# A change to a kernel

A Trainium2 kernel in raw Bass. Each change is traced through the code before it is run; then its result is given, and at the end why.

## The inputs

From the reference program:

~~~python
D_MODEL = 1024
BATCH = 1
SEQ = 256
DEPTH = 2
GRID_W = 64
CTX_LEN = 256
EPS = 1e-6
N_BRANCH = 4
BRANCH_W = 512
POOL_GROUPS = 4
POOL_GC = BRANCH_W // POOL_GROUPS
POOL_WINDOWS = (2, 4, 8, 16)
DIFF_HEADS = 4
DIFF_DH = 64
DIFF_DV = BRANCH_W // DIFF_HEADS
DIFF_QBLOCK = 128
ROPE_BASE = 10000.0
SGU_GROUPS = 4
SGU_GC = BRANCH_W // SGU_GROUPS
SGU_CHUNK = 128
NA_HEADS = 8
NA_DH = BRANCH_W // NA_HEADS
NA_WIN_R = 8
NA_WIN_C = 16
N_EXPERTS = 16
EC_CAPACITY = 2
D_EXPERT = 1024
COL_SIZES = (
    DIFF_HEADS * 2 * DIFF_DH,
    BRANCH_W,
    BRANCH_W,
    BRANCH_W,
    DIFF_HEADS * 2 * DIFF_DH,
    BRANCH_W,
    BRANCH_W,
    BRANCH_W,
    BRANCH_W,
    N_BRANCH * D_MODEL,
)
KV_COLS = sum(COL_SIZES[:4])
IN_COLS = sum(COL_SIZES)
kernel_name = "hybrid_gated_branch_dit_block"
_drawn_inputs = setup_inputs
def setup_inputs(seed: int = 0) -> dict:
    key = jax.random.key(seed)
    ks = jax.random.split(key, 24)
    nrm = lambda k, shape, s: jax.random.normal(k, shape, jnp.float32) * s
    D, L, E, F = D_MODEL, DEPTH, N_EXPERTS, D_EXPERT
    return {
        'x': nrm(ks[0], (BATCH, SEQ, D), 1.0),
        'c': nrm(ks[1], (BATCH, D), 1.0),
        'ctx': nrm(ks[2], (BATCH, CTX_LEN, D), 1.0),
        'c_ctx': nrm(ks[3], (D,), 1.0),
        'w_mod': nrm(ks[4], (L, D, 6 * D), 0.5 * D ** -0.5),
        'b_mod': nrm(ks[5], (L, 6 * D), 0.02),
        'norm1_g': 1.0 + nrm(ks[6], (L, D), 0.02),
        'norm2_g': 1.0 + nrm(ks[7], (L, D), 0.02),
        'w_in': nrm(ks[8], (L, D, IN_COLS), D ** -0.5),
        'pool_w': nrm(ks[9], (L, POOL_GROUPS, POOL_GC, POOL_GC), POOL_GC ** -0.5),
        'pool_scale': 1.0 + nrm(ks[10], (L, BRANCH_W), 0.1),
        'diff_lambda': nrm(ks[11], (L, 4, DIFF_DH), 0.1),
        'diff_subln_g': 1.0 + nrm(ks[12], (L, DIFF_DV), 0.02),
        'sgu_norm_g': 1.0 + nrm(ks[13], (L, BRANCH_W), 0.02),
        'sgu_w': nrm(ks[14], (L, SGU_GROUPS, SGU_CHUNK, SGU_CHUNK), SGU_CHUNK ** -0.5),
        'sgu_b': 1.0 + nrm(ks[15], (L, SGU_GROUPS, SGU_CHUNK), 0.1),
        'na_rpb': nrm(ks[16], (L, NA_HEADS, 2 * NA_WIN_R - 1, 2 * NA_WIN_C - 1), 0.1),
        'w_br': nrm(ks[17], (L, N_BRANCH, BRANCH_W, D), BRANCH_W ** -0.5),
        'w_out': nrm(ks[18], (L, D, D), D ** -0.5),
        'router_w': nrm(ks[19], (L, D, E), D ** -0.5),
        'moe_w1': nrm(ks[20], (L, E, D, F), D ** -0.5),
        'moe_w3': nrm(ks[21], (L, E, D, F), D ** -0.5),
        'moe_w2': nrm(ks[22], (L, E, F, D), F ** -0.5),
        'final_g': 1.0 + nrm(ks[23], (D,), 0.02),
    }
def setup_inputs(seed=0):
    import zlib
    import numpy as np
    out = dict(_drawn_inputs(seed))
    spreads = {}
    factors = {'norm1_g': 5.33,
     'norm2_g': 5.848,
     'diff_lambda': 3.451,
     'diff_subln_g': 8.0,
     'sgu_norm_g': 8.0,
     'sgu_b': 3.22,
     'na_rpb': 8.0,
     'final_g': 2.908}
    for name, (base, spread) in spreads.items():
        noise = np.random.default_rng([zlib.crc32(name.encode()), seed]).standard_normal(out[name].shape)
        drawn = base * np.exp(spread * noise) if base else spread * noise
        out[name] = __import__('jax').numpy.asarray(drawn.astype(out[name].dtype))
    for name, factor in factors.items():
        out[name] = (out[name] * factor).astype(out[name].dtype)
    return out
~~~

## The kernel

This version passes the check below. Parts that the changes do not touch are left out, as marked.

~~~python
import math
from contextlib import ExitStack
import numpy as np
import concourse.bass as bass
from concourse import mybir
D = 1024
T = 256
L = 2
GRID_W = 64
NBR = 4
E = 16
CAP = 2 * T // E
# ... lines 13 to 16 left out
KD = D // 128
MQ = 256
PQ = D // MQ
NEG = -1.0e30
NSLOT = 6
ESLOT = 12
EXTRA = NSLOT // 2
GROUPS = [("su", "f", 3584), ("sv", "t", 4096), ("pz", "f", 3072), ("dk", "f", 0), ("dv", "t", 512),
          ("nk", "f", 1024), ("nv", "t", 1536), ("dq", "f", 2048), ("nq", "f", 2560)]
KV = ("dk", "dv", "nk", "nv")
# ... lines 27 to 31 left out
MERGE_ORDER = (0, 2, 1, 3)
C_ID, C_FLIP, C_PERM = 0, 128, 256
# ... lines 34 to 41 stand in the diff
P_ALL = 1929
S_N1, S_N2, S_C, S_B = 0, 16, 32, 48
S_ALL = S_B + 4 * KD * L
def shape_constants():
    c = np.zeros((128, C_ALL), np.float32)
    p = np.arange(128)
    c[:, C_ID:C_ID + 128] = np.eye(128)
    c[:, C_FLIP:C_FLIP + 128] = np.eye(128)[::-1]
    c[p ^ 16, C_PERM + p] = 1.0
    nf = 16
    inv = (10000.0 ** (-np.arange(nf, dtype=np.float32) / nf)).astype(np.float32)
    t = np.arange(T)
    pos = np.stack([(t // GRID_W), (t % GRID_W)]).astype(np.float32)
    f = p % 64
    ang = pos[f // 32] * inv[f % 16][:, None]
    c[:, C_COS:C_COS + T] = np.cos(ang.astype(np.float32))
    c[:, C_SIN:C_SIN + T] = np.sin(ang.astype(np.float32)) * np.where(f % 32 < 16, -1.0, 1.0)[:, None]
    c[:, C_TRI:C_TRI + 128] = p[:, None] <= p[None, :]
    c[:, C_ONE:C_ONE + 128] = 1.0
    c[:, C_IOTA:C_IOTA + CAP] = 1.0 + np.arange(CAP)
    col = 63 - p % 64
    start = np.clip(col - NA_C // 2, 0, GRID_W - NA_C)
# ... lines 64 to 73 stand in the diff
        c[:, C_CNT + g * 16 + 8:C_CNT + g * 16 + 16] = 1.0 / n[-8:].astype(np.float32)
    return c
class Signal:
    def __init__(self, sem, per_layer):
        self.sem, self.per_layer = sem, per_layer
    def at(self, layer, count):
        return self.sem, sum(self.per_layer[:layer]) + count
def streams(l):
    return 2 if l < L - 1 else 1
# ... lines 83 to 89 left out
def w_units(l):
    units, later, nw, na, nt = [], [], 0, 0, 0
    for i, (name, kind, col) in enumerate(GROUPS):
        wide = name in KV or streams(l) == 2
        tiles = 4 if wide else 2
        for ch in range(4):
# ... lines 96 to 101 left out
                units.append(dict(kind="part", name=name, ch=ch, q=q, banks=[(nw + m) % 4 for m in range(tiles)]))
# ... lines 103 to 121 left out
    return u["kind"] == "w" or (u["kind"] == "part" and u["ch"] < 3) or (u["kind"] == "tile" and u["last"])
# ... lines 123 to 127 left out
def tr_units(l):
# ... lines 129 to 137 left out
                units.append(dict(kind="p", b=i - 1, a=1, by="dve", slot=i))
    for t, u in enumerate(units):
# ... lines 140 to 147 stand in the diff
    half, slots = NBR * KD // 2, attention_slots(l)
    steps = []
    for n in range(2 * half):
        u = dict(n=n, p=n // KD, v=n % KD, att=[], mod=[])
# ... lines 152 to 159 stand in the diff
    mods = [("mod", m) for m in u["mod"]]
    events = [("gates", 0)] + mods[:-1] + [("gates", 1)] + mods[-1:] + [("proj", None)]
    n, k, order = len(u["att"]), len(events), []
    for i, e in enumerate(events):
# ... lines 164 to 168 left out
def build(nc, A, out):
# ... lines 170 to 174 left out
    ctx = ExitStack()
    with ctx:
        def sb(name, shape, dt=f32, where=ctx):
            return where.enter_context(nc.sbuf_tensor(name, shape, dt))
        def signal(name, *per_layer):
            return Signal(ctx.enter_context(nc.semaphore(name)), list(per_layer))
        def counter(name):
            return ctx.enter_context(nc.semaphore(name))
        ring = sb("ring", [128, NSLOT, 1024])
        x = sb("x", [128, 4, D])
        with ExitStack() as rounded:
            arena_r = sb("arena_r", [128, 8, 2048], f32r, rounded)
            nab_r = sb("nab_r", [128, 8 * 6 * GRID_W], f32r, rounded)
        arena = sb("arena", [128, 8, 2048])
        nab_all = sb("nab", [128, 8 * 6 * GRID_W])
# ... lines 190 to 196 stand in the diff
        modp = sb("modp", [128, 2, MQ])
        modA = sb("modA", [128, 2, 2, KD])
        modB = sb("modB", [128, 2, 2, KD])
# ... lines 200 to 215 left out
        PS = ctx.enter_context(nc.psum_tensor("PS", [128, 8, 512], f32))
# ... lines 217 to 233 left out
        g1b = unit_of(6).rearrange("p (a b) -> p a b", a=2)
        htmp = unit_of(6).rearrange("p (a b) -> p a b", a=4)
        g2r = unit_of(7)[:, 0:D]
# ... lines 237 to 259 left out
        half = small[:, 12:16]
# ... lines 261 to 271 left out
        at = work[:, 4:6, :]
# ... lines 273 to 275 left out
        NT = [2 * streams(l) for l in range(L)]
# ... lines 277 to 280 left out
        extra_loaded = [counter(f"extra_loaded{i}") for i in range(EXTRA)]
        extra_used = counter("extra_used")
        consts_loaded = counter("consts_loaded")
# ... lines 284 to 304 stand in the diff
        xn_ready = signal("xn_ready", *NN)
        xt_ready = signal("xt_ready", 8, 8)
# ... lines 307 to 328 left out
        BL = [attention_blocks(l) for l in range(L)]
        NB = [len(b) for b in BL]
# ... lines 331 to 338 left out
        pv = signal("pv", *NB)
# ... lines 340 to 417 left out
        items, item_at = [], {}
        def item(kind, l, idx, release):
            item_at[kind, l, idx] = (len(items) % NSLOT, len(items) // NSLOT)
            items.append((kind, l, idx, release))
        def branch_items(n):
# ... lines 423 to 443 stand in the diff
                item("chunk", l, NW + NM + k, w_lo.at(l, NW + NM + k + 1))
        def mod_of(l, n):
            if l == 0:
                if n < MOD0:
                    return 0, n
                n -= MOD0
            first, second = mod_steps(l)
            return (first + second)[n]
        block = ctx.enter_context(nc.Block())
        def tr_banks(l):
            if l == 0:
                return [(s, kp) for s in range(2) for kp in range(4)]
            return [(s, kp) for kp in range(4) for s in range(2)]
        def mod_pairs(l):
# ... lines 458 to 464 stand in the diff
            return 2 * NT[l] - 4
# ... lines 466 to 474 left out
        def _(sync):
            w_mod_v = A["w_mod"].rearrange("l (k p) n -> l p k n", p=128)
# ... lines 477 to 481 left out
            def load_items(lo, hi):
                for n in range(lo, hi):
                    kind, l, idx, _ = items[n]
                    if n >= NSLOT:
# ... lines 486 to 495 stand in the diff
                        dst = dst[:, 0:512].rearrange("p (k n) -> p k n", k=4)
                    elif idx < NW:
                        _, form, c = GROUPS[idx // 4]
                        ch = idx % 4
                        if form == "f":
                            src = w_in_v[l, :, :, c + ch * 128:c + (ch + 1) * 128]
                            dst = dst.rearrange("p (k n) -> p k n", k=KD)
                        else:
                            src = w_in_v[l, :, 2 * ch:2 * ch + 2, c:c + 512]
                            dst = dst.rearrange("p (k n) -> p k n", k=2)
                    elif idx < NW + NM:
                        n_ = idx - NW
                        c = GATE_COL + MERGE_ORDER[n_ // KD] * D + (n_ % KD) * 128
                        src = w_in_v[l, :, :, c:c + 128]
                        dst = dst.rearrange("p (k n) -> p k n", k=KD)
# ... lines 511 to 519 stand in the diff
            at_item = 4
            for l in range(L):
                end = max(n for n, it in enumerate(items) if it[1] == l) + 1
                load_items(at_item, end)
                at_item = end
                G = GE[l]
                def load_pack(i, first):
                    n = 0
                    for w in experts:
                        for j in range(4):
                            for g in range(G):
                                src = w[l, ds(i * (G * 4) + (g * 4 + j), 1), :, :].rearrange("k p n -> p (k n)")
                                extra, s, turn = e_place(n, first)
                                if extra is not None:
                                    if extra == 0:
                                        for m in range(end - NSLOT, end):
                                            sync.wait_ge(*items[m][3])
# ... lines 537 to 547 left out
            sync.wait_ge(e_freed[1], L * (e_uses[1] + 1))
            sync.dma_start(fin_gain, A["final_g"]).then_inc(consts_loaded, 16)
            out_v = out.rearrange("o (m p) d -> p (o m) d", p=128)
            for m in range(2):
                sync.wait_ge(fin_act, m + 1)
                sync.wait_ge(fin_dve, m + 1)
                sync.dma_start(out_v[:, m, :], fin_out[:, m * D:(m + 1) * D]).then_inc(out_stored, 16)
            sync.wait_ge(out_stored, 32)
        @block.tensor
        def _(pe):
            def mm(o, a, b, first, last):
                return nc.tensor.matmul(o, a, b, start=first, stop=last)
            def take(key):
                slot, use = item_at[key]
                pe.wait_ge(loaded[slot], 16 * (use + 1))
                return ring[:, slot, :]
            def three(o, wh, wl, ah, al, first, last, weights_move):
                if weights_move:
                    mm(o, ah, wh, first, False)
                    mm(o, ah, wl, False, False)
                    return mm(o, al, wh, False, last)
# ... lines 569 to 625 stand in the diff
                    for kk in range(2):
                        for j in range(2):
                            k = 2 * kp + kk
# ... lines 629 to 644 stand in the diff
                tok = NS * T
                transposes(l, tr_banks(l)[4 if l == 0 else 0:])
# ... lines 647 to 653 left out
                    if u["kind"] == "tile":
# ... lines 655 to 776 left out
                done = MOD0 if l == 0 else 0
                for u in MERGE[l]:
                    n, j, v = u["n"], NW + u["n"], u["v"]
                    for what, arg in unit_events(u):
# ... lines 781 to 807 left out
                            i.then_inc(projs.sem, 1)
# ... lines 809 to 819 stand in the diff
                    pe.sem_inc(e_freed[s], 1)
                def output(k, m):
                    j = NW + NM + k
                    for n in range(2):
# ... lines 824 to 830 left out
                        elif k < KD - 2 and m == NT[l] - 1 and n == 1:
                            i.then_inc(chunk_sum.sem, 1)
# ... lines 833 to 840 stand in the diff
                pe.wait_ge(*m_lo.at(l, KD - 1))
# ... lines 842 to 909 left out
                G, R = GE[l], CAP * NS
                W = G * CAP
# ... lines 912 to 1005 left out
                combine(NP[l] - 1)
# ... lines 1007 to 1013 stand in the diff
            def high(l, j):
# ... lines 1015 to 1020 left out
                nc.scalar.activation(wr[:, j % 2, 0, :], ring[:, slot, :], ACT.Copy).then_inc(w_hi.sem, 1)
# ... lines 1022 to 1031 left out
            def modulate(l):
                act.wait_ge(*mod_ready.at(*MODULATED[l]))
                pairs = mod_pairs(l)
                def part_high(t):
# ... lines 1036 to 1039 left out
                    s, kp, _ = pairs[t]
# ... lines 1041 to 1043 left out
                for t in range(0, len(pairs), 2):
                    s, kp, turned = pairs[t]
# ... lines 1046 to 1060 left out
            for l in range(L):
                NS = streams(l)
# ... lines 1063 to 1084 left out
                    if u["kind"] == "tile":
# ... lines 1086 to 1102 left out
                def attention(i_):
                    for u in tr:
                        if u["slot"] == i_ and u["kind"] == "o":
                            _, s, qt, _ = blocks[4 * u["g"]]
                            act.wait_ge(*tr_made.at(l, u["t"] + 1))
                            act.wait_ge(*lam_ready.at(l, 1))
                            nc.scalar.activation(region["dq"][:, :, s * T + qt * 128:s * T + (qt + 1) * 128],
                                                 PS[:, 2 + u["t"] % 2, :].rearrange("p (a b) -> p a b", a=4),
                                                 ACT.Copy, scale=subg).then_inc(at_act.sem, 1)
# ... lines 1112 to 1123 left out
                    for u in tr:
                        if u["slot"] == i_ and u["by"] == "act" and u["kind"] == "p":
# ... lines 1126 to 1129 left out
                            if readers:
                                act.wait_ge(*pv.at(l, readers[-1] + 1))
                            nc.scalar.activation(at[:, u["t"] % 2, 0:nkt * 128], PS[:, 2 + u["t"] % 2, 0:nkt * 128],
                                                 ACT.Copy).then_inc(at_act.sem, 1)
                    g = (i_ - 5) // 4
                    if (i_ - 5) % 4 == 0 and 0 <= g < NG[l] and blocks[4 * g][0] == "diff":
                        act.wait_ge(*pv.at(l, 4 * g + 4))
# ... lines 1137 to 1139 left out
                    elif (i_ - 5) % 4 == 0 and 0 <= g < NG[l]:
                        _, s, qt, _ = blocks[4 * g]
                        act.wait_ge(*pv.at(l, 4 * g + 4))
# ... lines 1143 to 1158 stand in the diff
                    act.wait_ge(*at_act.at(l, tr_n["act"]))
                    act.wait_ge(*o_norm.at(l, NG[l]))
                    nc.scalar.activation(br_hi_of[b][:, k, 0:tok], branches[:, b, k, 0:tok], ACT.Copy)\
                        .then_inc(branch_hi.sem, 1)
                def projection_high(n):
# ... lines 1164 to 1169 left out
                    nc.scalar.activation(wbr[:, n % 2, 0, :], ring[:, slot, 0:512], ACT.Copy).then_inc(wbr_hi.sem, 1)
                for u in MERGE[l]:
# ... lines 1172 to 1185 left out
                            high(l, NW + n + 2)
                    if n >= HALF:
# ... lines 1188 to 1199 stand in the diff
                if l == 0:
                    act.wait_ge(*m_lo.at(l, KD))
                    act.dma_start(x[:, 0:2, :], A["x"].rearrange("o (m p) d -> p (o m) d", p=128)).then_inc(x_back, 16)
                    act.dma_start(x[:, 2:4, :], A["ctx"].rearrange("o (m p) d -> p (o m) d", p=128)).then_inc(x_back, 16)
                for k in range(2, KD):
                    high(l, NW + NM + k)
                def turned_copy(m):
                    act.wait_ge(*turned_x.at(l, 2 * m + 1))
                    nc.scalar.activation(xT[:, m, 0:512], PS[:, 2 * m, :], ACT.Copy).then_inc(turned_act.sem, 1)
                for m in range(NT[l]):
# ... lines 1210 to 1212 left out
                    if m == max(1, NT[l] - 2):
                        act.wait_ge(*shift_logits.at(l, 1))
                        rows = 32 * NT[l]
# ... lines 1216 to 1218 left out
                nc.scalar.activation(rconst[:, 0:NT[l], :], PS[:, 0, 0:rows].rearrange("p (m e) -> p m e", e=2 * E),
                                     ACT.Copy).then_inc(shift_copied.sem, 1)
# ... lines 1221 to 1260 left out
        def _(pool):
# ... lines 1262 to 1267 left out
            def load_bias(l):
                for h in range(8):
                    for r in range(2):
                        start = ((l * 8 + h) * RPB_R + (RPB_R // 2 - 3)) * RPB_C + RPB_C * r + RPB_C // 2 - 63
                        src = bass.AP(tensor=rpb_v.tensor, offset=rpb_v.offset + start,
# ... lines 1273 to 1275 left out
            def inverse_root(sq, mean, root, n, scale, ready):
                step(pool.tensor_scalar(mean[:, 0:n], sq, scale, EPS, ALU.mult, ALU.add))
                pool.tensor_tensor(root[:, 0:n], mean[:, 0:n], half[:, 0:n], ALU.pow).then_inc(ready, 1)
            def norm_roots(nn, n_streams):
                for s in range(n_streams):
                    pool.wait_ge(*sq_done.at(nn, 2 * s + 2))
                    c = slice(2 * s, 2 * s + 2)
                    inverse_root(ss[:, c], ms[:, c], rstd[:, c], 2, 1.0 / D, rstd_done.sem)
            pool.memset(cond[:, :, :], 0.0).then_inc(cond_ready, 1)
            pool.memset(half, -0.5).then_inc(half_ready, 1)
            pool.memset(rwm[:, :, KD * E:], 0.0).then_inc(half_ready, 1)
            pool.wait_ge(half_ready, 2)
            for l in range(L):
                NS = streams(l)
                tok = NS * T
# ... lines 1291 to 1296 stand in the diff
                load_bias(l)
                pool.wait_ge(*v_stats.at(l, 1))
                inverse_root(vmv[:, 0:2 * NS, 1], vms, vrstd, 2 * NS, 1.0, v_rstd.sem)
# ... lines 1300 to 1306 stand in the diff
                for g, w in enumerate(POOL_W):
                    z = region["pz"][:, g, 0:tok].rearrange("p (s t) -> p s t", s=NS)
# ... lines 1309 to 1327 left out
                pool.tensor_tensor(tb, tb, cst[:, C_MASK:C_MASK + GRID_W].unsqueeze(1).broadcast_to([128, 48, GRID_W]),
                                   ALU.add).then_inc(bias_masked.sem, 1)
# ... lines 1330 to 1332 left out
                for c in range(pool_adds(l)):
# ... lines 1334 to 1336 left out
                    pool.tensor_tensor(xs_, xs_, mix_tmp(c), ALU.add).then_inc(mix_x.sem, 1)
                norm_roots(2 * l + 1, NS)
            for m in range(2):
                pool.wait_ge(*sq_done.at(4, m + 1))
                inverse_root(ss[:, m:m + 1], ms[:, m:m + 1], rstd[:, m:m + 1], 1, 1.0 / D, rstd_done.sem)
        @block.vector
        def _(dve):
# ... lines 1344 to 1348 left out
            def low(l, j):
                if j >= NC_ALL:
                    return
                slot, _ = item_at["chunk", l, j]
                dve.wait_ge(*w_hi.at(l, j + 1))
# ... lines 1354 to 1361 stand in the diff
                g0 = (S_N1 if norm == 0 else S_N2) + KD * ml
                shift, scale = (stay[:, b:b + KD].unsqueeze(1).broadcast_to([128, 2, KD])
                                for b in (S_B + KD * (4 * ml + 2 * norm), S_B + KD * (4 * ml + 2 * norm + 1)))
# ... lines 1365 to 1368 left out
                nc.vector.tensor_tensor(modB[:, norm, :, :], cols[:, 0, :, :], shift, ALU.add).then_inc(mod_ready.sem, 1)
            def normalise(nn, s):
                dve.wait_ge(*rstd_done.at(nn, s + 1))
                for m in range(2 * s, 2 * s + 2):
                    nc.vector.tensor_scalar(xn[:, m, :], x[:, m, :], rstd[:, m:m + 1], None, ALU.mult)\
                        .then_inc(xn_ready.sem, 1)
            def modulate(l):
                dve.wait_ge(*mod_ready.at(*MODULATED[l]))
                pairs = mod_pairs(l)
                def part_low(t):
                    s, kp, _ = pairs[t]
# ... lines 1380 to 1384 left out
                for t in range(1, len(pairs), 2):
                    s, kp, turned = pairs[t]
                    dve.wait_ge(*xt_ready.at(l, turned + 1))
                    if t >= 4:
                        dve.wait_ge(*h_lo.at(l, t - 3))
                    for kk in range(2):
                        k = 2 * kp + kk
                        ins = nc.vector.tensor_scalar(htmp[:, t % 4, kk * T:(kk + 1) * T],
                                                      PS[:, 4 * s + kp, kk * T:(kk + 1) * T],
                                                      modA[:, 0, s, k:k + 1], modB[:, 0, s, k:k + 1],
                                                      ALU.mult, ALU.add)
                    ins.then_inc(tmp_dve.sem, 1)
                    if t > 1:
# ... lines 1398 to 1410 stand in the diff
                tok = NS * T
                lam_init = 0.8 - 0.6 * math.exp(-0.3 * l)
# ... lines 1413 to 1431 left out
                for u in units:
# ... lines 1433 to 1435 left out
                    if u.get("by") == "dve":
                        bank = PS[:, u["bank"], :]
                        if u["kind"] == "rope":
                            dve.wait_ge(*aux_sum.at(l, n_aux))
                            two = region[u["name"]][:, 2 * u["pair"]:2 * u["pair"] + 2, 0:T]
                            turned = work[:, 4, :].rearrange("p (a b) -> p a b", a=2)
# ... lines 1442 to 1459 left out
                            if u["kind"] == "tile":
# ... lines 1461 to 1566 left out
                for u in MERGE[l]:
# ... lines 1568 to 1573 left out
                    for (what, arg), after in zip(events, events[1:] + [(None, None)]):
# ... lines 1575 to 1578 left out
                        elif what == "proj":
# ... lines 1580 to 1584 left out
                            first = u["p"] == 0
                            dst = mT[l][:, v, :] if first else sgt[:, n % 2, 0:tok]
# ... lines 1587 to 1590 left out
                            if first:
                                dve.sem_inc(merged.sem, 1)
                            else:
# ... lines 1594 to 1605 stand in the diff
                        projection_low(n + 1)
# ... lines 1607 to 1613 left out
                rw = par[:, P_RW:P_RW + KD * E].rearrange("p (k e) -> p k e", k=KD)
                for s in range(NS):
# ... lines 1616 to 1622 stand in the diff
                    dve.wait_ge(*turned_x.at(l, 2 * m + h + 1))
                    nc.vector.tensor_copy(xT[:, m, h * 512:(h + 1) * 512], PS[:, 2 * m + h, :])\
                        .then_inc(turned_dve.sem, 1)
                def residual(c):
# ... lines 1627 to 1629 left out
                    nc.vector.tensor_tensor(xs_, xs_, mix_tmp(c), ALU.add).then_inc(mix_x.sem, 1)
# ... lines 1631 to 1642 left out
                rows = 32 * NT[l]
                dve.wait_ge(*logitsT.at(l, 1))
                nc.vector.tensor_copy(lgT[0:rows, :], PS[0:rows, logits_bank(l), 0:128]).then_inc(logitsT_copied.sem, 1)
# ... lines 1646 to 1652 left out
                nc.vector.tensor_tensor(lg, lg, rconst[:, 0:NT[l], 0:E], ALU.add).then_inc(logits_ready.sem, 1)
# ... lines 1654 to 1662 left out
                RE = NS * E
# ... lines 1664 to 1720 left out
                def pack(i, first, last):
# ... lines 1722 to 1743 left out
                    for h in range(2):
                        nc.vector.tensor_tensor(ysb[:, h * 512:(h + 1) * 512], PS[:, 4 + h, :],
                                                g2r[:, h * 512:(h + 1) * 512], ALU.mult).then_inc(y_ready.sem, 1)
                G = GE[l]
# ... lines 1748 to 1752 left out
                    pack(i, False, False)
# ... lines 1754 to 1760 stand in the diff
                dve.wait_ge(*rstd_done.at(4, m + 1))
                nc.vector.scalar_tensor_tensor(out=fin_out[:, m * D + 512:(m + 1) * D], in0=x[:, m, 512:1024],
                                               scalar=rstd[:, m:m + 1], in1=fin_gain[:, 512:1024], op0=ALU.mult,
                                               op1=ALU.mult).then_inc(fin_dve, 1)
def layout(inputs):
# ... lines 1766 to 1768 left out
    wide = lambda v: np.broadcast_to(v.reshape(1, -1), (128, v.size))
    par = np.zeros((L, 128, P_ALL), np.float32)
    stay = np.zeros((128, S_ALL), np.float32)
    for l in range(L):
# ... lines 1773 to 1780 left out
        stay[:, S_N1 + KD * l:S_N1 + KD * (l + 1)] = cols(a["norm1_g"][l], KD)
        stay[:, S_N2 + KD * l:S_N2 + KD * (l + 1)] = pairs(a["norm2_g"][l])
        for n, part in enumerate((0, 1, 3, 4)):
# ... lines 1784 to 1793 stand in the diff
    from concourse.bass_utils import run_bass_kernel_spmd
# ... lines 1795 to 1802 left out
~~~

## The check

Each version is built for the chip and then run in the instruction-level simulator with its race detector on. The run must end, and the outputs must be finite and agree with the reference within bounds. A version can fail by a data race, a semaphore race, a deadlock, NaN or inf, wrong values, a read of memory that it has not written, or a refusal by the build. The simulator fills memory that was never written with NaN and refuses most reads of bytes that still belong to an earlier tile.

## Change 1, to the kernel above

~~~diff
--- before.py
+++ after.py
@@ -34,8 +34,8 @@
 C_COS, C_SIN = 384, 640
 C_TRI, C_ONE = 896, 1024
 C_IOTA, C_MASK = 1152, 1184
-C_SELC, C_SELR, C_SELY = 1248, 1250, 1506
-C_CNT = 1634
+C_SELC = 1248
+C_CNT = 1256
 C_ALL = C_CNT + 4 * 16
 P_POOLW, P_SGUW, P_RW, P_SGUB, P_LAM = 0, 512, 1024, 1152, 1664
 P_PSC, P_SUBG, P_SGUG = 1920, 1924, 1925
@@ -64,10 +64,9 @@
     k = np.arange(GRID_W)
     inside = (k[None, :] >= start[:, None]) & (k[None, :] < start[:, None] + NA_C)
     c[:, C_MASK:C_MASK + GRID_W] = np.where(inside, 0.0, NEG)
-    for s in range(2):
-        c[p % 32 == s, C_SELC + s] = 1.0
-        c[p % 32 == s, C_SELR + 128 * s:C_SELR + 128 * s + 128] = 1.0
-        c[:, C_SELY:C_SELY + 128] += ((p % 32 == s)[:, None] & ((p // CAP) % 2 == s)[None, :])
+    for j in range(4):
+        for s in range(2):
+            c[32 * j + s, C_SELC + 2 * j + s] = 1.0
     for g, w in enumerate(POOL_W):
         n = np.clip(t + w // 2, 0, T) - np.clip(t - w // 2, 0, T)
         c[:, C_CNT + g * 16:C_CNT + g * 16 + 8] = 1.0 / n[:8].astype(np.float32)
@@ -140,8 +139,8 @@
         u["t"] = t
     return by_engine(units)
 def mod_steps(l):
-    first = [(l, q) for q in range(3 * PQ, 5 * PQ)] + ([(l + 1, q) for q in range(2 * PQ)] if l + 1 < L else [])
-    second = [(l, q) for q in range(2 * PQ, 3 * PQ)] + [(l, q) for q in range(5 * PQ, 6 * PQ)]
+    first = [(l, 3), (l, 4)] + ([(l + 1, 0), (l + 1, 1)] if l + 1 < L else [])
+    second = [(l, 2), (l, 5)]
     return first, second
 def merge_steps(l):
     first, second = mod_steps(l)
@@ -152,8 +151,8 @@
         if n < half:
             u["att"] = list(range(n * slots // half, (n + 1) * slots // half))
         todo, start, at_ = (first, 0, n) if n < half else (second, len(first), n - half)
-        u["mod"] = [(start + t // 2, t % 2)
-                    for t in range(at_ * 2 * len(todo) // half, (at_ + 1) * 2 * len(todo) // half)]
+        u["mod"] = [(start + t // KD, t % KD)
+                    for t in range(at_ * KD * len(todo) // half, (at_ + 1) * KD * len(todo) // half)]
         steps.append(u)
     return steps
 def unit_events(u):
@@ -190,7 +189,7 @@
         cst = sb("cst", [128, C_ALL])
         par = sb("par", [128, P_ALL])
         stay = sb("stay", [128, S_ALL])
-        bm = sb("bm", [6 * PQ, L, MQ])
+        bm = sb("bm", [128, 2, MQ])
         work = sb("work", [128, 9, 512])
         small = sb("small", [128, 256])
         cond = sb("cond", [128, KD, 32])
@@ -284,21 +283,20 @@
         x_loaded = counter("x_loaded")
         par_loaded = counter("par_loaded")
         bias_loaded = counter("bias_loaded")
+        gate_bias_loaded = counter("gate_bias_loaded")
         bias_masked = signal("bias_masked", 1, 1)
         half_ready = counter("half_ready")
         cond_ready = counter("cond_ready")
-        MOD0 = 2 * PQ
+        MOD0 = 2
         MODS = [len(mod_steps(l)[0]) + len(mod_steps(l)[1]) for l in range(L)]
         MS = [MOD0 + MODS[0], MODS[1]]
-        mod_half = signal("mod_half", *MS)
-        mod_sum = signal("mod_sum", *MS)
+        mod_step = signal("mod_step", *[KD * n for n in MS])
         mod_part = signal("mod_part", *MS)
         mod_cols = signal("mod_cols", 3, 1)
         mod_ready = signal("mod_ready", 3, 1)
         MODULATED = [(0, 1), (0, 3), (0, 2), (1, 1)]
-        NGB = [PQ * streams(l) + PQ for l in range(L)]
-        gate_bc = signal("gate_bc", *NGB)
-        gate_rows = signal("gate_rows", *NGB)
+        NGD = [16 * PQ * streams(l) + 16 * (16 if streams(l) == 2 else PQ) for l in range(L)]
+        gate_loaded = signal("gate_loaded", *NGD)
         NN = [2 * n for _, _, n in norms]
         sq_done = signal("sq_done", *NN)
         rstd_done = signal("rstd_done", *[n for _, _, n in norms[:4]], 2)
@@ -423,21 +421,21 @@
             if n < HALF - 1:
                 return [n]
             return [n, n + 1] if n == HALF - 1 else [m for m in (n + 1,) if m < NM]
-        def mod_item(l, n, half_):
-            item("mod", l, 2 * n + half_, (mod_sum if half_ else mod_half).at(l, n + 1))
+        def mod_item(l, n, k):
+            item("mod", l, KD * n + k, mod_step.at(l, KD * n + k + 1))
         for n in range(MOD0):
-            mod_item(0, n, 0)
-            mod_item(0, n, 1)
+            for k in range(KD):
+                mod_item(0, n, k)
         for l in range(L):
             for q in range(NW + 2):
                 item("chunk", l, q, w_lo.at(l, q + 1))
             done = MOD0 if l == 0 else 0
             for u in MERGE[l]:
-                for m_, half_ in u["mod"][:-1]:
-                    mod_item(l, done + m_, half_)
+                for m_, k in u["mod"][:-1]:
+                    mod_item(l, done + m_, k)
                 item("chunk", l, NW + u["n"] + 2, w_lo.at(l, NW + u["n"] + 3))
-                for m_, half_ in u["mod"][-1:]:
-                    mod_item(l, done + m_, half_)
+                for m_, k in u["mod"][-1:]:
+                    mod_item(l, done + m_, k)
                 for n in branch_items(u["n"]):
                     item("br", l, n, projs.at(l, n + 1) if n < HALF else wbr_lo.at(l, n - HALF + 1))
             for k in range(2, KD):
@@ -458,7 +456,7 @@
             order = tr_banks(l)
             return [(s, kp, order.index((s, kp))) for kp in range(4) for s in range(2)]
         def mod_bank(l, n):
-            return 5 + n % 2 if l == 0 and n < MOD0 else 7
+            return 5 + n if l == 0 and n < MOD0 else 7
         def logits_bank(l):
             return 2 if NT[l] == 4 else 4
         def pool_adds(l):
@@ -486,10 +484,8 @@
                         sync.wait_ge(*items[n - NSLOT][3])
                     dst = ring[:, n % NSLOT, :]
                     if kind == "mod":
-                        ml, q = mod_of(l, idx // 2)
-                        k0 = idx % 2 * (KD // 2)
-                        src = w_mod_v[ml, :, k0:k0 + KD // 2, q * MQ:(q + 1) * MQ]
-                        dst = dst.rearrange("p (k n) -> p k n", k=KD // 2)
+                        ml, part = mod_of(l, idx // KD)
+                        src = w_mod_v[ml, :, idx % KD, part * D:(part + 1) * D]
                     elif kind == "br":
                         p, v = idx // KD, idx % KD
                         src = w_br_v[l, MERGE_ORDER[p], :, :, v * 128:(v + 1) * 128]
@@ -511,9 +507,30 @@
                     else:
                         src = w_out_v[l, idx - NW - NM]
                     sync.dma_start(dst, src).then_inc(loaded[n % NSLOT], 16)
+                    if n - NSLOT - 1 in gate_ends:
+                        spread_gates(*gate_ends[n - NSLOT - 1])
+            def spread_gates(l, n):
+                ml, part = mod_of(l, n)
+                sync.wait_ge(*mod_part.at(l, n + 1))
+                sync.wait_ge(*pv.at(l, NB[l]))
+                for j in range(PQ):
+                    c = slice(j * MQ, (j + 1) * MQ)
+                    def row(s, copies):
+                        return modp[32 * j + s:32 * j + s + 1, n % 2, :].unsqueeze(1).broadcast_to([1, copies, MQ])
+                    if part == 2:
+                        for s in range(streams(ml)):
+                            sync.dma_start(g1b[:, s, c], row(s, 128)).then_inc(gate_loaded.sem, 16)
+                    elif streams(ml) == 1:
+                        sync.dma_start(g2r[:, c], row(0, 128)).then_inc(gate_loaded.sem, 16)
+                    else:
+                        for b in range(4):
+                            sync.dma_start(g2r[CAP * b:CAP * (b + 1), c], row(b % 2, CAP)).then_inc(gate_loaded.sem, 16)
+            gate_ends = {}
+            for n, (kind, l, idx, _) in enumerate(items):
+                if kind == "mod" and idx % KD == KD - 1 and mod_of(l, idx // KD)[1] % 3 == 2:
+                    gate_ends[n] = (l, idx // KD)
             sync.dma_start(stay[:, :], A["stay"]).then_inc(consts_loaded, 16)
             sync.dma_start(cst[:, :], A["cst"]).then_inc(consts_loaded, 16)
-            sync.dma_start(bm[:, :, :], A["b_mod"].rearrange("l (a b) -> a l b", b=MQ)).then_inc(consts_loaded, 16)
             load_items(0, 4)
             sync.dma_start(x[:, 0:2, :], A["x"].rearrange("o (m p) d -> p (o m) d", p=128)).then_inc(x_loaded, 16)
             sync.dma_start(x[:, 2:4, :], A["ctx"].rearrange("o (m p) d -> p (o m) d", p=128)).then_inc(x_loaded, 16)
@@ -569,57 +586,34 @@
                 mm(o, wh, ah, first, False)
                 mm(o, wh, al, False, False)
                 return mm(o, wl, ah, False, last)
-            bc = [0, 0]
             def mod_post(l, n):
-                ml, q = mod_of(l, n)
-                part, ch = q // PQ, q % PQ
+                part = mod_of(l, n)[1]
+                if part % 3 == 2:
+                    return
                 pe.wait_ge(*mod_part.at(l, n + 1))
-                if part % 3 == 2:
-                    for s in range(streams(ml) if part == 2 else 1):
-                        if bc[l] >= 2:
-                            pe.wait_ge(*gate_rows.at(l, bc[l] - 1))
-                        if part == 5 and streams(ml) == 2:
-                            pick = cst[:, C_SELY:C_SELY + 128]
-                        else:
-                            pick = cst[:, C_SELR + 128 * s:C_SELR + 128 * s + 128]
-                        mm(PS[:, bc[l] % 2, 0:MQ], pick, modp[:, n % 2, :], True, True).then_inc(gate_bc.sem, 1)
-                        bc[l] += 1
-                else:
-                    for c in range(MQ // 128):
-                        col = 256 + 32 * (part // 3) + 2 * ((part % 3) * KD + ch * (MQ // 128) + c)
-                        half_row = modp[:, n % 2, c::2] if part > 2 else modp[:, n % 2, c * 128:(c + 1) * 128]
-                        i = mm(PS[:, 7, col:col + 2], half_row,
-                               cst[:, C_SELC:C_SELC + 2], True, True)
-                    if part % 3 == 1 and ch == PQ - 1:
-                        i.then_inc(mod_cols.sem, 1)
-            def mod_chunk(l, n, half_):
-                ml, q = mod_of(l, n)
-                w = take(("mod", l, 2 * n + half_))
+                col = 256 + 32 * (part // 3) + 16 * (part % 3)
+                turned = PS[:, 7, col:col + 16].rearrange("p (j c s) -> p c j s", j=PQ, c=2)
+                for c in range(2):
+                    half_row = modp[:, n % 2, c::2] if part > 2 else modp[:, n % 2, c * 128:(c + 1) * 128]
+                    i = mm(turned[:, c, :, :], half_row, cst[:, C_SELC:C_SELC + 8], True, True)
+                if part % 3 == 1:
+                    i.then_inc(mod_cols.sem, 1)
+            def mod_chunk(l, n, k):
+                w = take(("mod", l, KD * n + k))
                 start = l == 0 and n < MOD0
-                if half_ == 0:
-                    if start and n >= 2:
-                        pe.wait_ge(*mod_part.at(l, n - 1))
-                    elif n and not start:
+                if k == 0:
+                    if n and not start:
                         pe.wait_ge(*mod_part.at(l, n))
                     if l == 0 and n == MOD0:
                         pe.wait_ge(*mod_ready.at(0, 1))
                     if n == (MOD0 if l == 0 else 0) + len(mod_steps(l)[0]):
                         pe.wait_ge(*mod_ready.at(l, 3 if l == 0 else 1))
                 o = PS[:, mod_bank(l, n), 0:MQ]
-                rows = q // PQ % 3 == 2
-                for j in range(4):
-                    i = nc.tensor.matmul(o[32 * j:32 * j + 32, :], cond[:, 4 * half_ + j, :], w[:, j * MQ:(j + 1) * MQ],
-                                         start=(half_ == 0), stop=(half_ == 1 and (j > 0 or not rows)),
+                for j in range(PQ):
+                    i = nc.tensor.matmul(o[32 * j:32 * j + 32, :], cond[:, k, :], w[:, j * MQ:(j + 1) * MQ],
+                                         start=(k == 0), stop=(k == KD - 1),
                                          tile_position=(0, 32 * j), skip_group_check=True)
-                if half_ == 0:
-                    i.then_inc(mod_half.sem, 1)
-                    return
-                if not rows:
-                    i.then_inc(mod_sum.sem, 1)
-                    return
-                nc.tensor.matmul(o[0:2, :], cst[0:6 * PQ, C_ID + q:C_ID + q + 1].broadcast_to([6 * PQ, 2]), bm[:, ml, :],
-                                 start=False, stop=True, tile_position=(0, 0), skip_group_check=True)\
-                    .then_inc(mod_sum.sem, 1)
+                i.then_inc(mod_step.sem, 1)
             def transposes(l, banks):
                 for s, kp in banks:
                     pe.wait_ge(*xn_ready.at(2 * l, 2 * s + 2))
@@ -629,16 +623,17 @@
                             i = nc.tensor.transpose(PS[:, 4 * s + kp, kk * T + j * 128:kk * T + (j + 1) * 128],
                                                     xn[:, 2 * s + j, k * 128:(k + 1) * 128], ident)
                     i.then_inc(xt_ready.sem, 1)
-            pe.wait_ge(consts_loaded, 48)
+            pe.wait_ge(consts_loaded, 32)
             pe.wait_ge(cond_ready, 2)
-            for n in range(MOD0):
-                mod_chunk(0, n, 0)
-                mod_chunk(0, n, 1)
-                if n:
-                    mod_post(0, n - 1)
-                if n == MOD0 - 2:
-                    transposes(0, tr_banks(0)[0:4])
-            mod_post(0, MOD0 - 1)
+            for k in range(KD):
+                mod_chunk(0, 0, k)
+            for k in range(KD - 2):
+                mod_chunk(0, 1, k)
+            mod_post(0, 0)
+            transposes(0, tr_banks(0)[0:4])
+            for k in range(KD - 2, KD):
+                mod_chunk(0, 1, k)
+            mod_post(0, 1)
             pe.wait_ge(*mod_ready.at(0, 1))
             for l in range(L):
                 NS = streams(l)
@@ -809,11 +804,10 @@
                         elif what == "att":
                             attention(arg)
                         else:
-                            m_, half_ = arg
-                            if half_ == 0 and m_:
+                            m_, k = arg
+                            if k == 0 and m_:
                                 mod_post(l, done + m_ - 1)
-                            mod_chunk(l, done + m_, half_)
-                mod_post(l, done + MODS[l] - 1)
+                            mod_chunk(l, done + m_, k)
                 pe.wait_ge(*projs.at(l, NM))
                 pe.wait_ge(*pv.at(l, nb))
                 for s in range(7):
@@ -833,8 +827,6 @@
                 for k in range(KD - 2):
                     pe.wait_ge(*w_lo.at(l, NW + NM + k + 1))
                     pe.wait_ge(*m_lo.at(l, k + 1))
-                    if k == 0:
-                        pe.wait_ge(*gate_rows.at(l, NGB[l]))
                     for m in range(NT[l]):
                         output(k, m)
                 pe.wait_ge(*w_lo.at(l, NW + NM + KD - 1))
@@ -1007,7 +999,7 @@
                 pe.wait_ge(*comb_x.at(l, 2 * NT[l] * NP[l]))
         @block.scalar
         def _(act):
-            act.wait_ge(consts_loaded, 48)
+            act.wait_ge(consts_loaded, 32)
             act.wait_ge(cond_ready, 1)
             nc.scalar.activation(cond[:, :, 0:2], stay[:, S_C:S_C + 16].rearrange("p (s k) -> p k s", s=2),
                                  ACT.Silu).then_inc(cond_ready, 1)
@@ -1143,16 +1135,6 @@
                         nc.scalar.activation(region["nq"][:, :, s * T + qt * 128:s * T + (qt + 1) * 128],
                                              PS[:, 4, :].rearrange("p (a b) -> p a b", a=4)[:, :, ::-1], ACT.Copy)\
                             .then_inc(o_norm.sem, 1)
-                bc = [0]
-                done = MOD0 if l == 0 else 0
-                def gate_rows_of(m_):
-                    ml, q = mod_of(l, done + m_)
-                    part, c = q // PQ, slice(q % PQ * MQ, (q % PQ + 1) * MQ)
-                    for s in range(streams(ml) if part == 2 else 1):
-                        act.wait_ge(*gate_bc.at(l, bc[0] + 1))
-                        nc.scalar.activation(g1b[:, s, c] if part == 2 else g2r[:, c], PS[:, bc[0] % 2, 0:MQ], ACT.Copy)\
-                            .then_inc(gate_rows.sem, 1)
-                        bc[0] += 1
                 def branch_high(t):
                     b, k = MERGE_ORDER[2 + t // 4], t % 4
                     act.wait_ge(*pv.at(l, nb))
@@ -1188,12 +1170,7 @@
                         projection_high(n + 1)
                     if HALF <= n < HALF + 4:
                         branch_high(4 + n - HALF)
-                    for m_, half_ in u["mod"]:
-                        if half_ == 0 and m_ > len(mod_steps(l)[0]):
-                            gate_rows_of(m_ - 1)
                 for k in range(KD):
-                    if k == KD - 1:
-                        gate_rows_of(MODS[l] - 1)
                     act.wait_ge(*merged.at(l, NM - KD + k + 1))
                     act.wait_ge(*chunk_sum.at(l, NW + NM))
                     nc.scalar.activation(hTr[:, 0, k, 0:tok], mT[l][:, k, :], ACT.Copy, scale=0.5).then_inc(m_hi.sem, 1)
@@ -1291,6 +1268,7 @@
                 if l:
                     pool.wait_ge(*logits.at(l - 1, 1))
                 pool.dma_start(par[:, :], A["par"][l]).then_inc(par_loaded, 16)
+                pool.dma_start(bm[:, :, :], A["gate_bias"][l]).then_inc(gate_bias_loaded, 16)
                 norm_roots(2 * l, 2)
                 if l == 0:
                     pool.wait_ge(*mod_ready.at(0, 1))
@@ -1300,7 +1278,7 @@
                 n = last_of(WU[l][0], "pz", "w")
                 pool.wait_ge(*w_act.at(l, n["act"]))
                 pool.wait_ge(*w_dve.at(l, n["dve"]))
-                pool.wait_ge(consts_loaded, 48)
+                pool.wait_ge(consts_loaded, 32)
                 PW = T + 16
                 za, zb = (work[:, 2 * i_:2 * i_ + 2, :].rearrange("p a b -> p (a b)")[:, 0:2 * PW].rearrange(
                     "p (s t) -> p s t", s=2) for i_ in (0, 1))
@@ -1354,8 +1332,14 @@
                 nc.vector.tensor_tensor(wr[:, j % 2, 1, :], ring[:, slot, :], wr[:, j % 2, 0, :].bitcast(f32),
                                         ALU.subtract).then_inc(w_lo.sem, 1)
             def mod_out(l, n):
-                dve.wait_ge(*mod_sum.at(l, n + 1))
-                nc.vector.tensor_copy(modp[:, n % 2, :], PS[:, mod_bank(l, n), 0:MQ]).then_inc(mod_part.sem, 1)
+                part = mod_of(l, n)[1]
+                dve.wait_ge(*mod_step.at(l, KD * (n + 1)))
+                if part % 3 < 2:
+                    nc.vector.tensor_copy(modp[:, n % 2, :], PS[:, mod_bank(l, n), 0:MQ]).then_inc(mod_part.sem, 1)
+                    return
+                dve.wait_ge(gate_bias_loaded, 16 * (l + 1))
+                nc.vector.tensor_tensor(modp[:, n % 2, :], PS[:, mod_bank(l, n), 0:MQ], bm[:, part // 3, :], ALU.add)\
+                    .then_inc(mod_part.sem, 1)
             def mod_columns(l, ml, norm, sec):
                 dve.wait_ge(*mod_cols.at(l, sec))
                 cols = PS[:, 7, 256 + 32 * norm:288 + 32 * norm].rearrange("p (a k s) -> p a s k", a=2, s=2)
@@ -1398,13 +1382,12 @@
                         part_low(t - 2)
                     part_low(t - 1)
                 part_low(len(pairs) - 1)
-            dve.wait_ge(consts_loaded, 48)
-            for n in range(MOD0):
-                mod_out(0, n)
-                if n == MOD0 - 3:
-                    dve.wait_ge(x_loaded, 32)
-                    normalise(0, 0)
-                    normalise(0, 1)
+            dve.wait_ge(consts_loaded, 32)
+            dve.wait_ge(x_loaded, 32)
+            mod_out(0, 0)
+            normalise(0, 0)
+            normalise(0, 1)
+            mod_out(0, 1)
             mod_columns(0, 0, 0, 1)
             for l in range(L):
                 NS = streams(l)
@@ -1594,12 +1577,12 @@
                                 nc.vector.tensor_tensor(mT[l][:, v, :], mT[l][:, v, :], dst, ALU.add)\
                                     .then_inc(merged.sem, 1)
                         elif what == "mod":
-                            m_, half_ = arg
-                            if half_ == 0 and m_ == len(mod_steps(l)[0]):
+                            m_, k = arg
+                            if k == 0 and m_ == len(mod_steps(l)[0]):
                                 mod_columns(l, l, 1, 3 if l == 0 else 1)
                                 if l + 1 < L:
                                     mod_columns(l, l + 1, 0, 3)
-                            if half_ == 1:
+                            if k == KD - 1:
                                 mod_out(l, done + m_)
                     low(l, NW + n + 2)
                     if n >= HALF:
@@ -1616,7 +1599,7 @@
                     ins = nc.vector.tensor_tensor(rwm[:, s, 0:KD * E].rearrange("p (k e) -> p k e", k=KD), rw, modA[:, 1, s, :].unsqueeze(2).broadcast_to([128, KD, E]),
                                                   ALU.mult)
                 ins.then_inc(rw_scaled.sem, 1)
-                dve.wait_ge(*gate_rows.at(l, NGB[l]))
+                dve.wait_ge(*gate_loaded.at(l, NGD[l]))
                 if l == 0:
                     dve.wait_ge(x_back, 32)
                 def turned_copy(m, h):
@@ -1754,7 +1737,7 @@
                 pack(NP[l] - 1, False, True)
                 add_combined(NP[l] - 1)
                 dve.wait_ge(*comb_x.at(l, 2 * NT[l] * NP[l]))
-            dve.wait_ge(consts_loaded, 64)
+            dve.wait_ge(consts_loaded, 48)
             for m in range(2):
                 nc.vector.tensor_tensor(fin_out[:, m * D:m * D + 512], x[:, m, 0:512], fin_gain[:, 0:512], ALU.mult)\
                     .then_inc(fin_scaled, 1)
@@ -1784,10 +1767,15 @@
             b = S_B + KD * (4 * l + n)
             v = a["b_mod"][l, part * D:(part + 1) * D]
             stay[:, b:b + KD] = pairs(v) if part > 2 else cols(v, KD)
+    gate_bias = np.zeros((L, 128, 2, MQ), np.float32)
+    for n, part in enumerate((2, 5)):
+        v = a["b_mod"][:, part * D:(part + 1) * D].reshape(L, PQ, MQ)
+        for s in range(2):
+            gate_bias[:, s::32, n, :] = v
     stay[:, S_C:S_C + KD] = cols(a["c"][0], KD)
     stay[:, S_C + KD:S_C + 2 * KD] = cols(a["c_ctx"], KD)
-    d = {n: a[n] for n in ("x", "ctx", "w_mod", "b_mod", "w_in", "w_br", "w_out", "na_rpb", "moe_w1", "moe_w3", "moe_w2")}
-    d.update(par=par, stay=stay, cst=shape_constants(), final_g=np.ascontiguousarray(wide(a["final_g"])))
+    d = {n: a[n] for n in ("x", "ctx", "w_mod", "w_in", "w_br", "w_out", "na_rpb", "moe_w1", "moe_w3", "moe_w2")}
+    d.update(par=par, stay=stay, cst=shape_constants(), gate_bias=gate_bias, final_g=np.ascontiguousarray(wide(a["final_g"])))
     return d
 def kernel(**inputs):
     import concourse.bacc as bacc
~~~

### Trace

1. The hunks in order.
 - Constants: `C_SELC` becomes 8 columns at 1248, `C_CNT` moves to 1256, and `C_SELR`/`C_SELY` go. The selector matrix is one-hot at row 32j+s, column 2j+s.
 - `mod_steps`/`merge_steps`: a mod step is now a whole part of 1024 columns, cut into KD = 8 slices of k.
 - `bm` becomes [128, 2, 256].
 - Semaphores: `gate_bias_loaded`, `mod_step` and `gate_loaded` (NGD) are added; `mod_half`, `mod_sum`, `gate_bc` and `gate_rows` go.
 - Items: `mod_item(l, n, k)` with release `mod_step`. `mod_bank` is 5+n at the start, else 7.
 - Sync: new mod source, and `spread_gates` triggered through `gate_ends`. The `consts_loaded` thresholds fall by 16.
 - PE: new `mod_post`, `mod_chunk` and prologue; the final `mod_post` and the `gate_rows` wait go.
 - ACT: `gate_rows_of` goes.
 - Pool: one DMA into `bm` per layer.
 - DVE: `mod_out` adds the bias for gates, the prologue is reordered, and the wait becomes `gate_loaded.at(l, NGD[l])`.
 - `layout`: `gate_bias` is added.

2. Columns of the turned modulation. The old column was `256 + 32*(part//3) + 2*((part%3)*KD + ch*2 + c)` plus s, so 16*(part%3)+4ch+2c+s. The new `"p (j c s) -> p c j s"` places (c, j, s) at 4j+2c+s from a base of 16*(part%3). These agree with j = ch. Selector column 2j+s picks row 32j+s, which is where `o[32*j:32*j+32]` put section j. `C_SELC` ends at 1256 = `C_CNT`. The mapping is right.

3. Does a `mod_post` with start=True in bank 7 clear an open accumulation's bits? The Trainium skill's PSUM page says that `first_mm` clears the bank in the written quadrants. In the merge, `mod_post` is called only at `k == 0`, before that chunk's first matmul, when the previous group has had k = 7. In the prologue, group n=1 is open in bank 6 while `mod_post(0, 0)` writes bank 7. The four quadrants of one group each start with their own k = 0 matmul. No partial sum is lost.

4. Reuse of `modp`. n=0 and n=2 share slot 0. `mod_out(0,2)` waits for `mod_step` 24, whose PE instructions follow `mod_post(0,0)`. n=7 overwrites n=5's slot 1; `mod_post(0,5)` precedes `mod_chunk(0,6,0)`, hence `mod_step` 64. DMA reads of slot 0 (n=6) and slot 1 (n=7) precede layer 1's `mod_out` through DVE's full `gate_loaded` wait. That orders them, provided those DMAs are issued.

5. Gate bias. `gate_bias[:, s::32, n, :]` fills rows 0,32,64,96 (+s) with the four 256-column sections. `bm[:, part // 3, :]` is 0 for part 2 and 1 for part 5. The layer 1 DMA follows `logits.at(0, 1)`, which depends on DVE work issued after the last layer 0 `mod_out`. Value and order hold.

6. The sum in `gate_loaded`. For l=0, part 2 gives 4 sections × 2 streams = 8 DMAs and part 5 gives 4 × 4 = 16; NGD[0] = 16*8 + 16*16 = 384. For l=1, 4 + 4 DMAs; NGD[1] = 128. The full total needs both parts. `g2r` rows: CAP = 32 and block b takes stream b%2, matching the old (m//CAP)%2.

7. Item counts. At l=0 the first half has 8*4/16 = 2 slices per unit and the second 8*2/16 = 1. At l=1 both halves give 1. For unit 31: at_ = 15, t = 15 only, so `u["mod"] = [(start+1, 7)]`, the last slice of part 5. `u["mod"][:-1]` is empty, so the items of unit 31 are chunk NW+33, then this mod item; call its index g. `branch_items(31)` is `[m for m in (32,) if m < NM]`, with NM = 32 = NBR*KD, so it is empty. Then `for k in range(2, KD)` adds six chunks, g+1 to g+6. The layer's last item is g+6.

8. When does sync issue the spread for part 5? The line is `if n - NSLOT - 1 in gate_ends: spread_gates(...)`, with NSLOT = 6. For gate_ends key g this needs n = g+7. `load_items(at_item, end)` runs to n = end-1 = g+6, where n-NSLOT-1 = g-1, which is chunk NW+33 and not a key. Layer 0's range therefore never triggers it.
 For comparison, part 2's last slice falls in unit 23, with many items after it, so its spread is issued inside the layer.

9. Could it be issued in time by layer 1's first item? Item g+7 is `("chunk", 1, 0)`, loaded by the next `load_items`. Between them in sync's program stand layer 0's `load_pack` streams, whose slots must be freed by PE. DVE stops at `dve.wait_ge(*gate_loaded.at(l, NGD[l]))`, with 128 of 384 reached in layer 0. That wait stands before `turned_copy` and `residual`, and before the logits and `pack`. PE's experts need their packed inputs, so PE frees no more expert slots than it can without them. Sync then waits on those slots before reaching item g+7. Some lines of `load_pack` are left out, but its `e_freed` protocol is visible in `sync.wait_ge(e_freed[1], ...)` and `pe.sem_inc(e_freed[s], 1)`.

10. Does anything avoid this at layer 1? There the item list ends at g'+6, and g'+7 does not exist. The only caller of `spread_gates` is the trigger in `load_items`. So part 5's four DMAs are never issued: `gate_loaded` gains 64 of the 128 for layer 1, and DVE's wait cannot be met on any schedule. This is independent of the hidden `load_pack` lines.

11. Remaining places. `spread_gates` for part 2 waits for `mod_part` and all of `pv`. Attention units all belong to n < 16, so this is no cycle: everything DVE needs before `mod_out` of part 2 lies at or before its item, already loaded.
 The source row broadcast keeps one partition in dim 0 and repeats inside it with step 0; the DMA page of the Trainium skill allows a source to repeat. Its shape [1,128,256] meets a destination [128,256] of equal element count; the skill does not say whether the builder accepts that.
 Could the part 2 DMA into `g1b` race with earlier users of unit 6? Some contents of that unit are in omitted lines; the `pv` wait covers the attention reads by PE.

12. Weighing. Arithmetic, counts and slot reuse hold. The possible shape refusal and an unseen user of unit 6 are only possibilities. The missing part 5 spread is certain: the trigger needs one more item than the layer has. DVE is forecast to stop on `gate_loaded` in layer 0, with sync held behind the expert slots, and the run does not end.

Verdict before the run: it deadlocks (chance of passing: 4 in 100).

### Result

The version deadlocked.

~~~text
DeadlockException: Deadlock detected!
simulate(): machine quiescent with 50 timeline(s) still parked — deadlock:
  core 0 I-10713: parked on SemWait { wait: SyncWait { sync_type: semaphore, id: 196, ant_name: Some("mix_gated"), wait_mode: sem_ge_imm, wait_value: Some(1), wait_reg: None }, receive_overhead_ns: 35 }
  core 0 I-11822: parked on SemWait { wait: SyncWait { sync_type: semaphore, id: 146, ant_name: Some("gate_loaded"), wait_mode: sem_ge_imm, wait_value: Some(384), wait_reg: None }, receive_overhead_ns: 11 }
  core 0 I-438: parked on SemWait { wait: SyncWait { sync_type: semaphore, id: 118, ant_name: Some("expert_freed0"), wait_mode: sem_ge_imm, wait_value: Some(2), wait_reg: None }, receive_overhead_ns: 0 }
[cut]
~~~

## Trying a fix

Steps 8 to 10 found this fault: `gate_loaded` parked at 384 is NGD[0], and `expert_freed0` parked at 2 is likely step 9's blocked expert stream. The trigger must fire at the layer's last item, g+6, so its offset becomes `NSLOT`. The message is cut.

~~~diff
--- before.py
+++ after.py
@@ -508,6 +508,6 @@
                         src = w_out_v[l, idx - NW - NM]
                     sync.dma_start(dst, src).then_inc(loaded[n % NSLOT], 16)
-                    if n - NSLOT - 1 in gate_ends:
-                        spread_gates(*gate_ends[n - NSLOT - 1])
+                    if n - NSLOT in gate_ends:
+                        spread_gates(*gate_ends[n - NSLOT])
             def spread_gates(l, n):
                 ml, part = mod_of(l, n)
~~~

Item g+6 now triggers part 5 in both layers, before the expert loads, and each key fires once. The totals 384 and 128 can be reached. Sync waits one item earlier for `mod_part`, but DVE needs no later item to produce it, for either part. The remaining risk is a race of the DMAs into `g1b` and `g2r` with an earlier user of units 6 and 7 in left-out lines, hidden so far by the deadlock. Chance of passing: 80 in 100.

The patched version passed the check.

The run confirms that both gate parts are now spread in each layer; the patched version was not run on a chip. The patch cures the fault. It gives up one item of slack: sync waits for part 2's `mod_part` and `pv` before the next load. "hidden so far by the deadlock" is false for layer 0's part 2 writes to `g1b`: their DMAs preceded it. The "likely" in the try concerns only the park on `expert_freed0` and rests on left-out `load_pack` lines.

## Why change 1 failed

The deciding rule comes from the code: a wait needs increments whose issue does not depend on that wait, and here, with the expert loads between one layer's items and the next, each layer's item range has to reach the trigger of every DMA that its wait counts. Before the change no item index was involved: PE produced the last section's rows in `mod_post(l, done + MODS[l] - 1)`, and ACT copied them in `gate_rows_of(MODS[l] - 1)`. A chip would hang too; the Trainium skill's page on debugging hangs names an unsatisfiable set of semaphore waits as a cause.

The trace in hindsight. The verdict was right, and by the real cause. Step 8 decided it, on step 7's count. Recounted: 384, 128, 64, six trailing chunks and `mod_step` 64 all hold.

Step 9 leaned on left-out lines of `load_pack`; the message fits its reading. Step 10 needed none of them. Step 11's two doubts, the shape of the broadcast source and an earlier user of `g1b`, stand in the patched version too, with the same row source and the same `pv` wait. Its pass shows that the check objects to neither; it settles nothing about the chip.

To carry over. When work is triggered at a fixed distance behind an item in a load loop, count the items that follow the last key in each layer. If the trigger index falls beyond the layer's end, look at what stands between it and the wait on that work.
